# A change to a kernel

A Trainium2 kernel in Tile for eight cores. Each change is traced through the code before it is run; then its result is given, and at the end why.

## The inputs

From the reference program:

~~~python
D_MODEL = 1024
BATCH = 1
SEQ = 256
DEPTH = 2
GRID_W = 64
CTX_LEN = 256
N_MOD = 9
D_FF = 2816
NA_HEADS = 8
NA_HEAD_DIM = 64
NA_WIDTH = NA_HEADS * NA_HEAD_DIM
NA_KH = 8
NA_KW = 16
POOL_WINDOWS = (2, 4, 8, 16)
POOL_GROUPS = len(POOL_WINDOWS)
POOL_WIDTH = D_MODEL - NA_WIDTH
POOL_GROUP_DIM = POOL_WIDTH // POOL_GROUPS
EVEN_IN_WIDTH = 3 * NA_WIDTH + POOL_WIDTH
EVEN_MIX_WIDTH = NA_WIDTH + POOL_WIDTH
CONV_WIDTH = D_MODEL
CONV_K = 3
N_EVEN = (DEPTH + 1) // 2
N_ODD = DEPTH // 2
RMS_EPS = 1e-6
NEG_INF = -1e30
kernel_name = "hybrid_natten_pool_shortconv_dit"
_drawn_inputs = setup_float32
def setup_float32(seed: int = 0) -> dict:
    key = jax.random.key(0)
    ks = jax.random.split(key, 18)
    D = D_MODEL
    def nrm(k, shape, s):
        return jax.random.normal(k, shape, jnp.float32) * s
    return {
        "x": nrm(ks[0], (BATCH, SEQ, D), 1.0),
        "c": nrm(ks[1], (BATCH, D), 1.0),
        "ctx": nrm(ks[2], (BATCH, CTX_LEN, D), 1.0),
        "c_ctx": nrm(ks[3], (D,), 1.0),
        "mod_w": nrm(ks[4], (DEPTH, D, N_MOD * D), 0.5 * D ** -0.5),
        "mod_b": nrm(ks[5], (DEPTH, N_MOD * D), 0.01),
        "norm_g": 1.0 + nrm(ks[6], (DEPTH, 3, D), 0.02),
        "ffn_w13": nrm(ks[7], (DEPTH, 2, D, 2 * D_FF), D ** -0.5),
        "ffn_w2": nrm(ks[8], (DEPTH, 2, D_FF, D), D_FF ** -0.5),
        "even_w_in": nrm(ks[9], (N_EVEN, D, EVEN_IN_WIDTH), D ** -0.5),
        "even_w_out": nrm(ks[10], (N_EVEN, EVEN_MIX_WIDTH, D), EVEN_MIX_WIDTH ** -0.5),
        "na_rpb": nrm(ks[11], (N_EVEN, NA_HEADS, 2 * NA_KH - 1, 2 * NA_KW - 1), 0.1),
        "pool_w": nrm(ks[12], (N_EVEN, POOL_GROUPS, POOL_GROUP_DIM, POOL_GROUP_DIM), POOL_GROUP_DIM ** -0.5),
        "pool_scale": 1.0 + nrm(ks[13], (N_EVEN, POOL_WIDTH), 0.1),
        "conv_w_in": nrm(ks[14], (N_ODD, D, 3 * CONV_WIDTH), D ** -0.5),
        "conv_w": nrm(ks[15], (N_ODD, CONV_K, CONV_WIDTH), CONV_K ** -0.5),
        "conv_w_out": nrm(ks[16], (N_ODD, CONV_WIDTH, D), CONV_WIDTH ** -0.5),
        "final_g": 1.0 + nrm(ks[17], (D,), 0.02),
    }
def setup_float32(seed=0):
    import zlib
    import numpy as np
    out = dict(_drawn_inputs(seed))
    spreads = {}
    factors = {'mod_b': 3.06, 'norm_g': 3.816, 'na_rpb': 8.0, 'final_g': 2.892}
    for name, (base, spread) in spreads.items():
        noise = np.random.default_rng([zlib.crc32(name.encode()), seed]).standard_normal(out[name].shape)
        drawn = base * np.exp(spread * noise) if base else spread * noise
        out[name] = jnp.asarray(drawn.astype(out[name].dtype))
    for name, factor in factors.items():
        out[name] = (out[name] * factor).astype(out[name].dtype)
    return out
def setup_inputs():
    return {k: jnp.asarray(v).astype(jnp.bfloat16) for k, v in setup_float32(0).items()}
~~~

## The kernel

This version passes the check below.

~~~python
import numpy as np
import ml_dtypes
from concourse import bass, mybir
BF = mybir.dt.bfloat16
F32 = mybir.dt.float32
FP = mybir.dt.float16
I32 = mybir.dt.int32
ACT = mybir.ActivationFunctionType
ALU = mybir.AluOpType
AX = mybir.AxisListType
ALL = ("core_a", "core_b", "hbm")
EPS = 1e-6
NEG = -1e30
HID = 352
RA, RB, RC = -3.334410949664985, 4.997395048512424, 0.37551865
MW = [128, 128, 96]
def input_shard_spec():
    return {
        "ffn_w2": (None, None, ALL, None),
        "na_rpb": (None, ALL, None, None),
        "pool_w": (None, ("core_a", "core_b"), "hbm", None),
        "pool_scale": (None, ("core_a", "core_b")),
        "conv_w": (None, None, ALL),
        "conv_w_out": (None, ALL, None),
    }
def _consts():
    ident = np.eye(128, dtype=np.float32)
    anti = ident[::-1]
    sel = np.zeros((128, 16), np.float32)
    sel[np.arange(128), np.arange(128) % 16] = 1.0
    c = np.arange(64)
    start = np.clip(c - 8, 0, 48)
    ok = (c[None, :] >= start[:, None]) & (c[None, :] < start[:, None] + 16)
    m = np.where(ok, 0.0, NEG).astype(np.float32)
    mask = np.zeros((128, 4, 64), np.float32)
    for p in range(128):
        mask[p] = m[63 - (p % 64)][None]
    a = np.zeros((4, 256, 256), np.float32)
    t = np.arange(256)
    for g, w in enumerate((2, 4, 8, 16)):
        lo = np.clip(t - w // 2, 0, 256)
        hi = np.clip(t - w // 2 + w, 0, 256)
        for i in range(256):
            a[g, lo[i]:hi[i], i] = 1.0 / (hi[i] - lo[i])
            a[g, i, i] -= 1.0
    left = np.float64(np.float32(EPS))
    epsm = np.zeros((128, 128), np.float32)
    for p in range(4):
        epsm[p] = np.float32(ml_dtypes.bfloat16(left))
        left -= np.float64(epsm[p, 0])
    base = np.concatenate([ident, anti, sel, epsm, mask.reshape(128, 256)], axis=1)
    return base.astype(ml_dtypes.bfloat16), a.astype(ml_dtypes.bfloat16)
def kernel(tc, ins, outs):
    nc = tc.nc
    out = outs[0]
    V, S, G, T, Q = nc.vector, nc.scalar, nc.gpsimd, nc.tensor, nc.sync
    pid = Q.partition_id()
    base_np, pool_np = _consts()
    base_c = nc.inline_tensor(base_np, name="base_const")
    pool_c = nc.inline_tensor(pool_np, name="pool_const")
    scr = nc.dram_tensor("rpb_scratch", [7, 128], BF)
    with (
        tc.sbuf_pool(name="wp", bufs=1) as wp,
        tc.sbuf_pool(name="mwp", bufs=2) as mwp,
        tc.sbuf_pool(name="cm", bufs=1) as cm,
        tc.sbuf_pool(name="wk", bufs=2) as wk,
        tc.psum_pool(name="ps", bufs=1) as pp,
    ):
        rcv = [cm.tile([128, 1024], BF, name=f"rcv{i}") for i in range(8)]
        hnb = [cm.tile([128, 8, 8, 16], FP, name=f"hn{i}") for i in range(10)]
        mdr = [cm.tile([128, 24, 2], F32, name=f"mdr{i}") for i in range(6)]
        fin = [cm.tile([128, 1024], BF, name=f"fin{i}") for i in range(2)]
        shared = [t[:] for t in rcv + hnb + mdr + fin]
        groups = [list(range(8))]
        engines = {mybir.EngineType.PE, mybir.EngineType.DVE, mybir.EngineType.Activation,
                   mybir.EngineType.Pool, mybir.EngineType.SP}
        with tc.manual_schedule(engines=engines), tc.collective(replica_groups=groups, shared_outs=shared, sems=38) as cc:
            nsem = [0]
            def bcast(dst, src, **kw):
                sem = cc.sems[nsem[0]]
                nsem[0] += 1
                inc = cc.remote_dma_broadcast_einops(dst, src, remote_sem=sem, **kw)
                cc.wait_inc(sem, inc, acquire=[dst])
            def psum(tag, shape, dt=F32):
                return pp.tile(shape, dt, name="ps_" + tag, tag=tag)
            base = cm.tile([128, 656], BF, name="base")
            rowsA = wk.tile([16, 128], BF, name="rowsA", bufs=1)
            S.dma_start(out=base[:], in_=base_c[:])
            Q.dma_start(out=rowsA[0:8, :], in_=ins["c"][0].rearrange("(k p) -> k p", p=128))
            Q.dma_start(out=rowsA[8:16, :], in_=ins["c_ctx"][:].rearrange("(k p) -> k p", p=128))
            ident, anti, sel = base[:, 0:128], base[:, 128:256], base[:, 256:272]
            epsm, maskc = base[:, 272:400], base[:, 400:656]
            mwt = {}
            def load_mw(l, g):
                t = mwp.tile([128, 8, 384], BF, name="mw", tag="mw")
                v = ins["mod_w"][l].rearrange("(k p) n -> p k n", p=128)
                mwt[l, g] = t
                return [Q.dma_start(out=t[:], in_=v[:, :, bass.ds(pid * 384 + 3072 * g, 384)])]
            def after(inst, *loads):
                for load in loads:
                    for d in load():
                        tc.add_manual_dep(
                            d.ins, inst.ins.name,
                            mybir.DependencyInfo(mybir.DependencyClass.Sync, mybir.DependencyReason.DATA),
                            reason="load window")
            load_mw(0, 0)
            xin = wk.tile([64, 1024], BF, name="xin", bufs=1)
            for c4 in range(4):
                src = ins["x"] if c4 < 2 else ins["ctx"]
                Q.dma_start(out=xin[16 * c4:16 * c4 + 16, :],
                            in_=src[0, bass.ds(pid * 16 + 128 * (c4 % 2), 16), :])
            rowsB = wk.tile([128, 128], BF, name="rowsB", bufs=1)
            S.dma_start(out=rowsB[0:72, :], in_=ins["mod_b"][0].rearrange("(k p) -> k p", p=128))
            S.dma_start(out=rowsB[72:120, :], in_=ins["norm_g"].rearrange("l g (k p) -> (l g k) p", p=128))
            S.dma_start(out=rowsB[120:128, :], in_=ins["final_g"][:].rearrange("(k p) -> k p", p=128))
            rowsC = wk.tile([76, 128], BF, name="rowsC", bufs=1)
            S.dma_start(out=rowsC[0:72, :], in_=ins["mod_b"][1].rearrange("(k p) -> k p", p=128))
            S.dma_start(out=rowsC[72:75, :], in_=ins["conv_w"][0])
            S.dma_start(out=rowsC[75:76, :], in_=ins["pool_scale"][:, :])
            rrow = wk.tile([7, 128], BF, name="rrow", bufs=1)
            V.memset(rrow[:], 0.0)
            S.dma_start(out=rrow[:, 48:79], in_=ins["na_rpb"][0, 0, 4:11, :])
            S.dma_start(out=scr[:, :], in_=rrow[:])
            braw = wk.tile([128, 2, 4, 64], BF, name="braw", bufs=1)
            for i in range(2):
                for r2 in range(2):
                    S.dma_start(out=braw[64 * r2:64 * r2 + 64, i],
                                in_=bass.AP(scr, (2 - 2 * i + r2) * 128, [[1, 64], [128, 4], [1, 64]]))
            w13t, w2t = {}, {}
            def load_ffn(l, i):
                t = wp.tile([128, 8, 2 * HID], BF, name=f"w13_{l}{i}")
                v = ins["ffn_w13"][l, i].rearrange("(k p) n -> p k n", p=128)
                u = wp.tile([128, 3, 1024], BF, name=f"w2_{l}{i}")
                w = ins["ffn_w2"][l, i]
                w13t[l, i], w2t[l, i] = t, u
                return (
                    lambda: [Q.dma_start(out=t[:, :, 0:HID], in_=v[:, :, bass.ds(pid * HID, HID)])],
                    lambda: [Q.dma_start(out=t[:, :, HID:2 * HID], in_=v[:, :, bass.ds(pid * HID + 2816, HID)])],
                    lambda: [Q.dma_start(out=u[:, 0:2, :], in_=w[0:256].rearrange("(j p) n -> p j n", p=128)),
                             Q.dma_start(out=u[0:96, 2, :], in_=w[256:352])],
                )
            ldf = {(l, i): load_ffn(l, i) for l in range(2) for i in range(2)}
            ev = ins["even_w_in"][0].rearrange("(k p) n -> p k n", p=128)
            wkq = wp.tile([128, 8, 128], BF, name="wkq")
            wvu = wp.tile([128, 8, 128], BF, name="wvu")
            wcomb = wp.tile([128, 1024], BF, name="wcomb")
            wop = wp.tile([128, 1024], BF, name="wop")
            pq = Q.snap(pid // 2)
            pmat = wp.tile([128, 2, 256], BF, name="pmat")
            pw = wp.tile([64, 128], BF, name="pw")
            def load_kq():
                return [Q.dma_start(out=wkq[:, :, 0:64], in_=ev[:, :, bass.ds(pid * 64 + 512, 64)]),
                        Q.dma_start(out=wkq[:, :, 64:128], in_=ev[:, :, bass.ds(pid * 64, 64)])]
            def load_vu():
                return [Q.dma_start(out=wvu[:, :, 0:64], in_=ev[:, :, bass.ds(pid * 64 + 1024, 64)]),
                        Q.dma_start(out=wvu[:, :, 64:128], in_=ev[:, :, bass.ds(pid * 64 + 1536, 64)])]
            def load_eout():
                return [
                    Q.dma_start(out=pw[:], in_=ins["pool_w"][0, 0]),
                    Q.dma_start(out=wop[:], in_=ins["even_w_out"][0, bass.ds(pq * 128 + 512, 128), :]),
                    Q.dma_start(out=wcomb[0:64, :], in_=ins["even_w_out"][0, bass.ds(pid * 64, 64), :]),
                    Q.dma_start(out=pmat[:],
                                in_=pool_c[bass.ds(pq, 1), :, :].rearrange("o (j p) n -> p (o j) n", p=128)),
                ]
            wcv = wp.tile([128, 8, 3, 128], BF, name="wcv")
            cv = ins["conv_w_in"][0].rearrange("(k p) n -> p k n", p=128)
            wco = wp.tile([128, 1024], BF, name="wco")
            def load_cv(j):
                return lambda: [Q.dma_start(out=wcv[:, :, j, :], in_=cv[:, :, bass.ds(pid * 128 + 1024 * j, 128)])]
            def load_wco():
                return [Q.dma_start(out=wco[:], in_=ins["conv_w_out"][0])]
            ones = cm.tile([128, 128], BF, name="ones")
            V.memset(ones[:], 1.0 / 1024.0)
            one1 = cm.tile([128, 64], BF, name="one1")
            V.memset(one1[:], 1.0)
            pA = psum("m", [128, 16], BF)
            T.transpose(pA[:], rowsA[:], ident[0:16, 0:16])
            scf = cm.tile([128, 8, 2], F32, name="scf")
            S.activation(scf[:].rearrange("p k s -> p s k"), pA[:].rearrange("p (s k) -> p s k", s=2), ACT.Silu)
            sc = cm.tile([128, 8, 2, 2], BF, name="sc")
            V.tensor_copy(sc[:, :, 0, :], scf[:])
            V.tensor_tensor(sc[:, :, 1, :], scf[:], sc[:, :, 0, :], ALU.subtract)
            md = {}
            def mods(l, g):
                t = mwt[l, g]
                pm = psum("m", [128, 3, 2, 2])
                for j in range(3):
                    for k in range(8):
                        T.matmul(pm[:, j], lhsT=t[:, k, j * 128:(j + 1) * 128], rhs=sc[:, k],
                                 start=k == 0, stop=k == 7)
                pay = wk.tile([128, 3, 2], F32, name="mpay", tag="mpay")
                r = V.tensor_reduce(pay[:], pm[:].rearrange("p j h s -> p j s h"), AX.X, ALU.add)
                i = l * 3 + g
                bcast(mdr[i][:], pay[:], repeat="R p j s -> S p (R j) s")
                return r
            def mods_in(l, g):
                i = l * 3 + g
                m = cm.tile([128, 24, 2], F32, name=f"md{i}")
                bsrc = (colB if l == 0 else colC)[:, 24 * g:24 * g + 24]
                V.tensor_tensor(m[:], mdr[i][:], bsrc.unsqueeze(2).to_broadcast([128, 24, 2]), ALU.add)
                n = 2 if (l == 0 and g < 2) else 1
                gs = cm.tile([128, 2, 8], F32, name=f"gs{i}")
                for s in range(n):
                    V.scalar_tensor_tensor(gs[:, s, :], m[:, 8:16, s], 1.0, gcol(l, g), ALU.add, ALU.mult)
                gt = cm.tile([128, 2, 8], F32, name=f"gt{i}")
                for s in range(n):
                    V.tensor_scalar(gt[:, s, :], m[:, 16:24, s], 1.0 if g == 1 else 0.5, None, ALU.mult)
                md[l, g] = (gs, m, gt)
            def bk(ap):
                return ap.unsqueeze(2).to_broadcast([128, 8, 16])
            def rstd(v, n):
                y = wk.tile([128, n], F32, name="ny", tag=f"ny{n}")
                V.tensor_scalar(y[:].bitcast(I32), v.bitcast(I32), -0.5, 1597463007.0, ALU.mult, ALU.add)
                a = wk.tile([128, n], F32, name="na", tag=f"na{n}")
                V.tensor_tensor(a[:], y[:], y[:], ALU.mult)
                h = wk.tile([128, n], F32, name="nb", tag=f"nb{n}")
                V.tensor_tensor(h[:], a[:], v, ALU.mult)
                q = wk.tile([128, n], F32, name="nq", tag=f"nq{n}")
                V.scalar_tensor_tensor(q[:], h[:], RA, h[:], ALU.add, ALU.mult)
                r = wk.tile([128, n], F32, name="nr", tag=f"nr{n}")
                V.scalar_tensor_tensor(r[:], q[:], RB, y[:], ALU.add, ALU.mult)
                return r
            nh = [0]
            nr = [0]
            def a2a(ysb):
                i = nr[0] % 8
                nr[0] += 1
                bcast(rcv[i][:], ysb, rearrange="R (S t) d -> S (R t) d")
                return rcv[i]
            class Chain:
                def __init__(self, rc, x_old, gate, name):
                    self.rc, self.x_old, self.gate, self.name = rc, x_old, gate, name
                def res(self, gcols):
                    ps = psum("s", [128, 8, 16])
                    for k in range(8):
                        T.matmul(ps[:, k, :], lhsT=self.rc[:, k * 128:(k + 1) * 128], rhs=sel, start=True, stop=True)
                    t1 = wk.tile([128, 8, 16], F32, name="t1", tag="t1")
                    V.tensor_tensor(t1[:], ps[:], bk(self.gate), ALU.mult)
                    xn = cm.tile([128, 8, 16], F32, name=self.name)
                    V.tensor_tensor(xn[:], t1[:], self.x_old, ALU.add)
                    sq = wk.tile([128, 8, 16], BF, name="sq", tag="sq")
                    S.activation(sq[:], xn[:], ACT.Square)
                    xg = wk.tile([128, 8, 16], F32, name="xg", tag="xg")
                    V.tensor_tensor(xg[:], xn[:], bk(gcols), ALU.mult)
                    self.x, self.sq, self.xg = xn, sq, xg
                def rnorm(self):
                    st = psum("st", [128, 16])
                    T.matmul(st[:], lhsT=epsm, rhs=one1[:, 0:16], start=True, stop=False)
                    for k in range(8):
                        T.matmul(st[:], lhsT=ones[:], rhs=self.sq[:, k, :], start=False, stop=k == 7)
                    return rstd(st[:], 16)
                def norm(self, shift):
                    r = self.rnorm()
                    xr = wk.tile([128, 8, 16], F32, name="xr", tag="xr")
                    V.tensor_tensor(xr[:], self.xg[:], r[:].unsqueeze(1).to_broadcast([128, 8, 16]), ALU.mult)
                    self.z = wk.tile([128, 8, 16], FP, name="z", tag="z", bufs=4)
                    return V.tensor_tensor(self.z[:], xr[:], bk(shift), ALU.add)
                def send(self):
                    return send_hn(self.z[:])
            def send_hn(z):
                i = nh[0] % 10
                nh[0] += 1
                bcast(hnb[i][:], z, repeat="R p k t -> S p R k t")
                return hnb[i]
            def evict_y(y0, y1):
                ysb = wk.tile([128, 1024], BF, name="ysb", tag="ysb", bufs=3)
                S.copy(ysb[:, 0:512], y0[:])
                e = V.tensor_copy(ysb[:, 512:1024], y1[:])
                return e, a2a(ysb[:])
            def ffn(hn, l, i, fill):
                w13, w2 = w13t[l, i], w2t[l, i]
                def at(n):
                    for f in fill.get(n, ()):
                        f()
                hs = []
                for m in range(3):
                    mp = MW[m]
                    ps = psum(f"ab{m}", [128, 2, 128])
                    for ab in range(2):
                        for k in range(8):
                            T.matmul(ps[0:mp, ab, :], lhsT=w13[:, k, ab * HID + m * 128:ab * HID + m * 128 + mp],
                                     rhs=hn[:, :, k, :], start=k == 0, stop=k == 7)
                        if ab == 0:
                            sa = wk.tile([128, 128], F32, name="sa", tag=f"sa{m}")
                            self_i = S.activation(sa[0:mp, :], ps[0:mp, 0, :], ACT.Silu)
                            if m == 0 and "early" in fill:
                                after(self_i, *fill["early"])
                            at(2 * m)
                    h = wk.tile([128, 128], BF, name="h", tag=f"h{m}")
                    V.tensor_tensor(h[0:mp, :], sa[0:mp, :], ps[0:mp, 1, :], ALU.mult)
                    hs.append(h)
                    at(2 * m + 1)
                ysb = wk.tile([128, 1024], BF, name="ysb", tag="ysb", bufs=3)
                for n in range(2):
                    y = psum(f"y{n}", [128, 512])
                    for m in range(3):
                        mp = MW[m]
                        T.matmul(y[:], lhsT=hs[m][0:mp, :], rhs=w2[0:mp, m, n * 512:(n + 1) * 512],
                                 start=m == 0, stop=m == 2)
                    e = S.copy(ysb[:, n * 512:(n + 1) * 512], y[:])
                    if n == 0:
                        at(6)
                if "evict" in fill:
                    after(e, *fill["evict"])
                return a2a(ysb[:])
            pX = psum("y0", [128, 8, 64], BF)
            for k in range(8):
                T.transpose(pX[:, k, :], xin[:, k * 128:(k + 1) * 128], ident[0:64, 0:64])
            xr4 = cm.tile([128, 4, 8, 16], F32, name="xr4")
            V.tensor_copy(xr4[:].rearrange("p c k t -> p k c t"), pX[:].rearrange("p k (c t) -> p k c t", c=4))
            sq4 = wk.tile([128, 4, 8, 16], BF, name="sq4", bufs=1)
            S.activation(sq4[:], xr4[:], ACT.Square)
            ldf[0, 0][0]()
            mi = mods(0, 0)
            after(mi, ldf[0, 0][1])
            st4 = psum("st", [128, 64])
            T.matmul(st4[:], lhsT=epsm, rhs=one1[:], start=True, stop=False)
            for k in range(8):
                T.matmul(st4[:], lhsT=ones[:], rhs=sq4[:, :, k, :], start=False, stop=k == 7)
            pB = psum("y1", [128, 128], BF)
            T.transpose(pB[:], rowsB[:], ident)
            colB = cm.tile([128, 128], F32, name="colB")
            V.tensor_copy(colB[:, 0:72], pB[:, 0:72])
            V.tensor_scalar(colB[:, 72:128], pB[:, 72:128], RC, None, ALU.mult)
            gcol = lambda l, i: colB[:, 72 + (l * 3 + i) * 8:72 + (l * 3 + i) * 8 + 8]
            fg = colB[:, 120:128]
            r4 = rstd(st4[:], 64)
            xn4 = wk.tile([128, 4, 8, 16], F32, name="xn4", bufs=1)
            V.tensor_tensor(xn4[:], xr4[:],
                            r4[:].rearrange("p (c t) -> p c t", c=4).unsqueeze(2).to_broadcast([128, 4, 8, 16]),
                            ALU.mult)
            hn0 = [None] * 4
            mods_in(0, 0)
            gs, m, _ = md[0, 0]
            for c4 in (2, 3, 0, 1):
                s = c4 // 2
                xg = wk.tile([128, 8, 16], F32, name="xg", tag="xg")
                V.tensor_tensor(xg[:], xn4[:, c4], bk(gs[:, s, :]), ALU.mult)
                z = wk.tile([128, 8, 16], FP, name="z", tag="z", bufs=4)
                zi = V.tensor_tensor(z[:], xg[:], bk(m[:, 0:8, s]), ALU.add)
                if c4 == 2:
                    after(zi, ldf[0, 0][2])
                hn0[c4] = send_hn(z[:])
            xres = [xr4[:, c4] for c4 in range(4)]
            pC = psum("y1", [128, 76], BF)
            T.transpose(pC[:], rowsC[:], ident[0:76, 0:76])
            colC = cm.tile([128, 76], F32, name="colC")
            V.tensor_copy(colC[:], pC[:])
            bias = cm.tile([128, 2, 512], BF, name="bias")
            V.memset(bias[:, :, 256:512], 0.0)
            for i in range(2):
                V.tensor_tensor(bias[:, i, 0:256], braw[:, i].rearrange("p a b -> p (a b)"), maskc, ALU.add)
            ch = [None] * 4
            hn1 = [None] * 4
            def R(c, lg):
                return lambda: ch[c].res(md[lg][0][:, c // 2, :])
            def N(c, lg, *loads):
                return lambda: after(ch[c].norm(md[lg][1][:, 0:8, c // 2]), *loads)
            def start_chain(c, rc, lg, tag):
                ch[c] = Chain(rc, xres[c], md[lg][2][:, c // 2, :], f"{tag}_{c}")
            def fold():
                pP = psum("m", [128, 64], BF)
                T.transpose(pP[:], pw[:], ident[0:64, 0:64])
                pwT = wk.tile([128, 64], BF, name="pwT", bufs=1)
                V.tensor_scalar(pwT[:], pP[:], colC[:, 75:76], None, ALU.mult)
                for n in range(2):
                    pW = psum("m", [128, 512])
                    T.matmul(pW[64:128, :], lhsT=pwT[:], rhs=wop[:, n * 512:(n + 1) * 512], start=True, stop=True)
                    S.copy(wcomb[64:128, n * 512:(n + 1) * 512], pW[64:128, :])
            lm = lambda l, g: (lambda: load_mw(l, g))
            L1 = (0, 1)
            rc = ffn(hn0[2], 0, 0, {"early": [lm(0, 1)], "evict": [load_kq, load_vu]})
            start_chain(2, rc, (0, 0), "x1")
            mods(0, 1)
            rc = ffn(hn0[3], 0, 0, {1: [lambda: mods_in(0, 1)], 5: [R(2, L1)], 6: [N(2, L1)], "evict": [load_eout]})
            start_chain(3, rc, (0, 0), "x1")
            hn1[2] = ch[2].send()
            rc = ffn(hn0[0], 0, 0, {5: [R(3, L1)], 6: [N(3, L1)], "evict": [lm(0, 2), ldf[0, 1][0]]})
            start_chain(0, rc, (0, 0), "x1")
            hn1[3] = ch[3].send()
            rc = ffn(hn0[1], 0, 0, {1: [fold], 5: [R(0, L1)], 6: [N(0, L1, ldf[0, 1][1])]})
            start_chain(1, rc, (0, 0), "x1")
            hn1[0] = ch[0].send()
            S.preload_act_table(ACT.Exp)
            kc = cm.tile([64, 4, 128], FP, name="kc")
            vc = cm.tile([128, 4, 64], FP, name="vc")
            qc = cm.tile([64, 2, 128], FP, name="qc")
            uc = cm.tile([128, 2, 64], FP, name="uc")
            order4 = (2, 3, 0, 1)
            def proj_kq(c, tag):
                ps = psum(tag, [64, 2, 128])
                for j in range(2 if c < 2 else 1):
                    for k in range(8):
                        T.matmul(ps[:, j, :], lhsT=wkq[:, k, 64 * j:64 * j + 64], rhs=hn1[c][:, :, k, :],
                                 start=k == 0, stop=k == 7)
                S.copy(kc[:, c, :], ps[:, 0, :])
                if c < 2:
                    V.tensor_scalar(qc[:, c, :], ps[:, 1, :], 0.125, None, ALU.mult)
            identh = cm.tile([128, 128], FP, name="identh")
            V.tensor_copy(identh[:], ident)
            vut = {}
            def proj_vu(c, tag):
                ps = psum(tag, [128, 128])
                n = 128 if c < 2 else 64
                for k in range(8):
                    T.matmul(ps[0:n, :], lhsT=wvu[:, k, 0:n], rhs=hn1[c][:, :, k, :], start=k == 0, stop=k == 7)
                vut[c] = wk.tile([128, 128], FP, name="vut", tag="vut")
                V.tensor_copy(vut[c][0:n], ps[0:n])
            def trans_vu(c, tag):
                n = 128 if c < 2 else 64
                pv = psum(tag, [128, 128], FP)
                T.transpose(pv[:, 0:n], vut[c][0:n], identh[0:n, 0:n])
                V.tensor_copy(vc[:, c, :], pv[:, 0:64])
                if c < 2:
                    V.tensor_copy(uc[:, c, :], pv[:, 64:128])
            proj_kq(2, "ab0")
            proj_vu(2, "ab1")
            proj_kq(3, "ab0")
            proj_vu(3, "ab1")
            trans_vu(2, "ab2")
            trans_vu(3, "ab2")
            R(1, L1)()
            mods(0, 2)
            N(1, L1, ldf[0, 1][2])()
            hn1[1] = ch[1].send()
            proj_kq(0, "ab0")
            proj_vu(0, "ab1")
            trans_vu(0, "ab2")
            mods_in(0, 2)
            sps = [psum(f"y{i}", [128, 512]) for i in range(2)]
            for i in range(2):
                T.matmul(sps[i][:], lhsT=anti, rhs=bias[:, i, :], start=True, stop=False)
            T.matmul(sps[0][:, 256:512], lhsT=qc[:, 0, :], rhs=kc[:, 2:4].rearrange("p c t -> p (c t)"),
                     start=False, stop=False)
            T.matmul(sps[0][:, 0:128], lhsT=qc[:, 0, :], rhs=kc[:, 0, :], start=False, stop=False)
            proj_kq(1, "ab0")
            T.matmul(sps[0][:, 128:256], lhsT=qc[:, 0, :], rhs=kc[:, 1, :], start=False, stop=True)
            T.matmul(sps[1][:, 256:512], lhsT=qc[:, 1, :], rhs=kc[:, 2:4].rearrange("p c t -> p (c t)"),
                     start=False, stop=False)
            T.matmul(sps[1][:, 0:256], lhsT=qc[:, 1, :], rhs=kc[:, 0:2].rearrange("p c t -> p (c t)"),
                     start=False, stop=True)
            proj_vu(1, "ab1")
            trans_vu(1, "ab0")
            mix = cm.tile([128, 256], BF, name="mix")
            pd = psum("ab2", [128, 256])
            for j in range(2):
                T.matmul(pd[64:128, :], lhsT=uc[:, j, :], rhs=pmat[:, j, :], start=j == 0, stop=j == 1)
            pes, dgs = [], []
            for i in range(2):
                nm = wk.tile([128, 1], F32, name="nm", tag="nm")
                V.reduce_max(nm[:], sps[i][:], AX.X, negate=True)
                pe = wk.tile([128, 512], FP, name="pe", tag="pe")
                sm = wk.tile([128, 1], F32, name="sm", tag="sm")
                S.activation(pe[:], sps[i][:], ACT.Exp, bias=nm[:], scale=1.0, accum_out=sm[:])
                pes.append((pe, sm))
            V.tensor_copy(mix[64:128, :], pd[64:128, :])
            for i in range(2):
                pe, sm = pes[i]
                rs = wk.tile([128, 1], F32, name="rs", tag="rs")
                V.reciprocal(rs[:], sm[:])
                dg = wk.tile([128, 128], FP, name="dg", tag="dg")
                V.tensor_scalar(dg[:], ident, rs[:], None, ALU.mult)
                pt = psum(("m", "ab2")[i], [128, 4, 128])
                for j in range(4):
                    T.matmul(pt[:, j, :], lhsT=pe[:, j * 128:(j + 1) * 128], rhs=dg[:], start=True, stop=True)
                pts = wk.tile([128, 4, 128], FP, name="pts", tag="pts")
                V.tensor_copy(pts[:, 0:2], pt[:, 0:2])
                S.copy(pts[:, 2:4], pt[:, 2:4])
                po = psum(("st", "s")[i], [128, 128])
                for j in range(4):
                    T.matmul(po[0:64, :], lhsT=vc[:, j, :], rhs=pts[:, j, :], start=j == 0, stop=j == 3)
                V.tensor_copy(mix[0:64, i * 128:(i + 1) * 128], po[0:64, :])
                ys = []
                for n in range(2):
                    y = psum(f"ab{n}", [128, 512])
                    T.matmul(y[:], lhsT=mix[:, i * 128:(i + 1) * 128], rhs=wcomb[:, n * 512:(n + 1) * 512],
                             start=True, stop=True)
                    ys.append(y)
                xres[i] = ch[i].x[:]
                e, rc = evict_y(*ys)
                start_chain(i, rc, L1, "x2")
            S.preload_act_table(ACT.Silu)
            after(e, lm(1, 0))
            L = (0, 2)
            hn = [None, None]
            for c in range(2):
                R(c, L)()
                N(c, L)()
                hn[c] = ch[c].send()
            def ffn_stage(l, i, lg, nx, e0, z0, z1):
                for c in range(2):
                    xres[c] = ch[c].x[:]
                rc = ffn(hn[0], l, i, {"evict": e0, 1: [lambda: mods_in(*nx)]})
                start_chain(0, rc, lg, f"x{l}{i}")
                rc = ffn(hn[1], l, i, {5: [R(0, nx)], 6: [N(0, nx, *z0)]})
                start_chain(1, rc, lg, f"x{l}{i}")
                hn[0] = ch[0].send()
                R(1, nx)()
            mods(1, 0)
            ffn_stage(0, 1, (0, 2), (1, 0), ldf[1, 0][0:2], [lm(1, 1)], [])
            mods(1, 1)
            N(1, (1, 0), ldf[1, 0][2])()
            hn[1] = ch[1].send()
            ffn_stage(1, 0, (1, 0), (1, 1), [load_cv(1), load_cv(2), load_cv(0)], [lm(1, 2)], [])
            N(1, (1, 1), load_wco, ldf[1, 1][0])()
            hn[1] = ch[1].send()
            for c in range(2):
                xres[c] = ch[c].x[:]
            zp = cm.tile([128, 258], F32, name="zp")
            V.memset(zp[:, 0:1], 0.0)
            V.memset(zp[:, 257:258], 0.0)
            pj = [psum(f"ab{j}", [128, 2, 128]) for j in range(3)]
            cgs = cm.tile([128, 2, 128], F32, name="cgs")
            tap = lambda j: colC[:, 72 + j:73 + j]
            cb = [cm.tile([128, 128], F32, name=f"cb{c}") for c in range(2)]
            def conv_in(c, js):
                for j in js:
                    for k in range(8):
                        T.matmul(pj[j][:, c, :], lhsT=wcv[:, k, j, :], rhs=hn[c][:, :, k, :],
                                 start=k == 0, stop=k == 7)
            def conv_z(c):
                S.copy(cgs[:, c], pj[1][:, c])
                V.tensor_tensor(zp[:, 1 + 128 * c:129 + 128 * c], cgs[:, c], pj[2][:, c], ALU.mult)
            def conv_ab(c):
                a = wk.tile([128, 128], F32, name="ca", tag="ca")
                V.tensor_scalar(a[:], zp[:, 128 * c:128 * c + 128], tap(0), None, ALU.mult)
                V.scalar_tensor_tensor(cb[c][:], zp[:, 128 * c + 1:128 * c + 129], tap(1), a[:], ALU.mult, ALU.add)
            def conv_out(c):
                d = wk.tile([128, 128], F32, name="cd", tag="cd")
                V.scalar_tensor_tensor(d[:], zp[:, 128 * c + 2:128 * c + 130], tap(2), cb[c][:], ALU.mult, ALU.add)
                e = wk.tile([128, 128], BF, name="ce", tag="ce")
                V.tensor_tensor(e[:], d[:], pj[0][:, c], ALU.mult)
                ys = []
                for n in range(2):
                    y = psum(f"y{n}", [128, 512])
                    T.matmul(y[:], lhsT=e[:], rhs=wco[:, n * 512:(n + 1) * 512], start=True, stop=True)
                    ys.append(y)
                return evict_y(*ys)
            conv_in(0, (1, 2, 0))
            conv_z(0)
            conv_ab(0)
            mods(1, 2)
            conv_in(1, (1, 2))
            conv_z(1)
            conv_in(1, (0,))
            for c in range(2):
                e, rc = conv_out(c)
                start_chain(c, rc, (1, 1), "x5")
                if c == 0:
                    conv_ab(1)
            after(e, ldf[1, 1][1], ldf[1, 1][2])
            mods_in(1, 2)
            L = (1, 2)
            for c in range(2):
                R(c, L)()
                N(c, L)()
                hn[c] = ch[c].send()
            for c in range(2):
                xres[c] = ch[c].x[:]
            def final(c):
                r = ch[c].rnorm()
                z = wk.tile([128, 8, 16], BF, name="zo", tag="zo")
                V.tensor_tensor(z[:], ch[c].xg[:], r[:].unsqueeze(1).to_broadcast([128, 8, 16]), ALU.mult)
                pf = psum("m", [16, 8, 128], BF)
                for k in range(8):
                    T.transpose(pf[:, k, :], z[:, k, :], ident)
                pay = wk.tile([16, 1024], BF, name="fpay", tag="fpay")
                V.tensor_copy(pay[:], pf[:].rearrange("t k p -> t (k p)"))
                return pay
            def gather(c, pay):
                bcast(fin[c][:], pay[:], repeat="R t d -> S (R t) d")
                Q.dma_start(out=out[0, 128 * c:128 * c + 128, :], in_=fin[c][:])
            pays = [None, None]
            def final0():
                pays[0] = final(0)
            rc = ffn(hn[0], 1, 1, {})
            start_chain(0, rc, (1, 2), "x6")
            rc = ffn(hn[1], 1, 1, {5: [lambda: ch[0].res(fg)], 6: [final0]})
            start_chain(1, rc, (1, 2), "x6")
            gather(0, pays[0])
            ch[1].res(fg)
            gather(1, final(1))
~~~

## The check

Each version is built for the chip and then run in the instruction-level simulator with its race detector on. The run must end, and the outputs must be finite and agree with the reference within bounds. A version can fail by a data race, a semaphore race, a deadlock, NaN or inf, wrong values, a read of memory that it has not written, or a refusal by the build. The simulator fills memory that was never written with NaN and refuses most reads of bytes that still belong to an earlier tile. Tile gives a tile its slot at its first write; tiles of one tag take their slots in the order in which the code first writes them, while other ready work may be reordered; a deadlock over slots is found when the kernel is built. The race detector takes semaphore waits and drains, with what follows from them, as order. Queue order serves between TensorE's matmuls and transposes, except in the row-tile case below; on another engine it does not order a compute instruction's write after an earlier compute instruction's read, whatever the distance. It also counts as data races, when nothing orders them, two engines on one PSUM bank and 32-partition quadrant, reads included; two matmuls from different row tiles of one tiling mode into one bank and quadrant; and two Pool instructions in which different Q7 cores both read or both write the same 16 partitions, the cores being counted from each operand's start partition. A wait on an engine's compute instruction covers its earlier compute instructions. Most reads of SBUF or PSUM bytes last written under another tensor's name are refused, padding included.

## Change 1, to the kernel above

~~~diff
--- before.py
+++ after.py
@@ -83,11 +83,18 @@
                 cc.wait_inc(sem, inc, acquire=[dst])
             def psum(tag, shape, dt=F32):
                 return pp.tile(shape, dt, name="ps_" + tag, tag=tag)
+            S.preload_act_table(ACT.Silu)
             base = cm.tile([128, 656], BF, name="base")
+            S.dma_start(out=base[:], in_=base_c[:])
             rowsA = wk.tile([16, 128], BF, name="rowsA", bufs=1)
-            S.dma_start(out=base[:], in_=base_c[:])
             Q.dma_start(out=rowsA[0:8, :], in_=ins["c"][0].rearrange("(k p) -> k p", p=128))
             Q.dma_start(out=rowsA[8:16, :], in_=ins["c_ctx"][:].rearrange("(k p) -> k p", p=128))
+            xin = wk.tile([64, 1024], BF, name="xin", bufs=1)
+            xpid = S.partition_id()
+            for c4 in range(4):
+                src, eng, r = (ins["x"], S, xpid) if c4 < 2 else (ins["ctx"], Q, pid)
+                eng.dma_start(out=xin[16 * c4:16 * c4 + 16, :],
+                              in_=src[0, bass.ds(r * 16 + 128 * (c4 % 2), 16), :])
             ident, anti, sel = base[:, 0:128], base[:, 128:256], base[:, 256:272]
             epsm, maskc = base[:, 272:400], base[:, 400:656]
             mwt = {}
@@ -104,28 +111,10 @@
                             mybir.DependencyInfo(mybir.DependencyClass.Sync, mybir.DependencyReason.DATA),
                             reason="load window")
             load_mw(0, 0)
-            xin = wk.tile([64, 1024], BF, name="xin", bufs=1)
-            for c4 in range(4):
-                src = ins["x"] if c4 < 2 else ins["ctx"]
-                Q.dma_start(out=xin[16 * c4:16 * c4 + 16, :],
-                            in_=src[0, bass.ds(pid * 16 + 128 * (c4 % 2), 16), :])
             rowsB = wk.tile([128, 128], BF, name="rowsB", bufs=1)
             S.dma_start(out=rowsB[0:72, :], in_=ins["mod_b"][0].rearrange("(k p) -> k p", p=128))
             S.dma_start(out=rowsB[72:120, :], in_=ins["norm_g"].rearrange("l g (k p) -> (l g k) p", p=128))
             S.dma_start(out=rowsB[120:128, :], in_=ins["final_g"][:].rearrange("(k p) -> k p", p=128))
-            rowsC = wk.tile([76, 128], BF, name="rowsC", bufs=1)
-            S.dma_start(out=rowsC[0:72, :], in_=ins["mod_b"][1].rearrange("(k p) -> k p", p=128))
-            S.dma_start(out=rowsC[72:75, :], in_=ins["conv_w"][0])
-            S.dma_start(out=rowsC[75:76, :], in_=ins["pool_scale"][:, :])
-            rrow = wk.tile([7, 128], BF, name="rrow", bufs=1)
-            V.memset(rrow[:], 0.0)
-            S.dma_start(out=rrow[:, 48:79], in_=ins["na_rpb"][0, 0, 4:11, :])
-            S.dma_start(out=scr[:, :], in_=rrow[:])
-            braw = wk.tile([128, 2, 4, 64], BF, name="braw", bufs=1)
-            for i in range(2):
-                for r2 in range(2):
-                    S.dma_start(out=braw[64 * r2:64 * r2 + 64, i],
-                                in_=bass.AP(scr, (2 - 2 * i + r2) * 128, [[1, 64], [128, 4], [1, 64]]))
             w13t, w2t = {}, {}
             def load_ffn(l, i):
                 t = wp.tile([128, 8, 2 * HID], BF, name=f"w13_{l}{i}")
@@ -181,6 +170,10 @@
             V.tensor_copy(sc[:, :, 0, :], scf[:])
             V.tensor_tensor(sc[:, :, 1, :], scf[:], sc[:, :, 0, :], ALU.subtract)
             md = {}
+            def warm(n):
+                w = psum("w", [128, 512])
+                for _ in range(n):
+                    T.matmul(w[:], lhsT=ident, rhs=base[:, 0:512], start=True, stop=True)
             def mods(l, g):
                 t = mwt[l, g]
                 pm = psum("m", [128, 3, 2, 2])
@@ -231,11 +224,13 @@
                 def __init__(self, rc, x_old, gate, name):
                     self.rc, self.x_old, self.gate, self.name = rc, x_old, gate, name
                 def res(self, gcols):
-                    ps = psum("s", [128, 8, 16])
+                    ss = psum("s", [128, 256])
+                    ps, self.st = ss[:, 0:128].rearrange("p (k t) -> p k t", k=8), ss[:, 128:144]
                     for k in range(8):
                         T.matmul(ps[:, k, :], lhsT=self.rc[:, k * 128:(k + 1) * 128], rhs=sel, start=True, stop=True)
+                    T.matmul(self.st, lhsT=epsm, rhs=one1[:, 0:16], start=True, stop=False)
                     t1 = wk.tile([128, 8, 16], F32, name="t1", tag="t1")
-                    V.tensor_tensor(t1[:], ps[:], bk(self.gate), ALU.mult)
+                    V.tensor_tensor(t1[:], ps, bk(self.gate), ALU.mult)
                     xn = cm.tile([128, 8, 16], F32, name=self.name)
                     V.tensor_tensor(xn[:], t1[:], self.x_old, ALU.add)
                     sq = wk.tile([128, 8, 16], BF, name="sq", tag="sq")
@@ -244,11 +239,9 @@
                     V.tensor_tensor(xg[:], xn[:], bk(gcols), ALU.mult)
                     self.x, self.sq, self.xg = xn, sq, xg
                 def rnorm(self):
-                    st = psum("st", [128, 16])
-                    T.matmul(st[:], lhsT=epsm, rhs=one1[:, 0:16], start=True, stop=False)
                     for k in range(8):
-                        T.matmul(st[:], lhsT=ones[:], rhs=self.sq[:, k, :], start=False, stop=k == 7)
-                    return rstd(st[:], 16)
+                        T.matmul(self.st, lhsT=ones[:], rhs=self.sq[:, k, :], start=False, stop=k == 7)
+                    return rstd(self.st, 16)
                 def norm(self, shift):
                     r = self.rnorm()
                     xr = wk.tile([128, 8, 16], F32, name="xr", tag="xr")
@@ -281,11 +274,11 @@
                             T.matmul(ps[0:mp, ab, :], lhsT=w13[:, k, ab * HID + m * 128:ab * HID + m * 128 + mp],
                                      rhs=hn[:, :, k, :], start=k == 0, stop=k == 7)
                         if ab == 0:
-                            sa = wk.tile([128, 128], F32, name="sa", tag=f"sa{m}")
-                            self_i = S.activation(sa[0:mp, :], ps[0:mp, 0, :], ACT.Silu)
-                            if m == 0 and "early" in fill:
-                                after(self_i, *fill["early"])
                             at(2 * m)
+                    sa = wk.tile([128, 128], F32, name="sa", tag=f"sa{m}")
+                    si = S.activation(sa[0:mp, :], ps[0:mp, 0, :], ACT.Silu)
+                    if m == 0 and "early" in fill:
+                        after(si, *fill["early"])
                     h = wk.tile([128, 128], BF, name="h", tag=f"h{m}")
                     V.tensor_tensor(h[0:mp, :], sa[0:mp, :], ps[0:mp, 1, :], ALU.mult)
                     hs.append(h)
@@ -310,10 +303,23 @@
             V.tensor_copy(xr4[:].rearrange("p c k t -> p k c t"), pX[:].rearrange("p k (c t) -> p k c t", c=4))
             sq4 = wk.tile([128, 4, 8, 16], BF, name="sq4", bufs=1)
             S.activation(sq4[:], xr4[:], ACT.Square)
+            rowsC = wk.tile([76, 128], BF, name="rowsC", bufs=1)
+            S.dma_start(out=rowsC[0:72, :], in_=ins["mod_b"][1].rearrange("(k p) -> k p", p=128))
+            S.dma_start(out=rowsC[72:75, :], in_=ins["conv_w"][0])
+            S.dma_start(out=rowsC[75:76, :], in_=ins["pool_scale"][:, :])
+            rrow = wk.tile([7, 128], BF, name="rrow", bufs=1)
+            V.memset(rrow[:], 0.0)
+            S.dma_start(out=rrow[:, 48:79], in_=ins["na_rpb"][0, 0, 4:11, :])
+            S.dma_start(out=scr[:, :], in_=rrow[:])
             ldf[0, 0][0]()
             mi = mods(0, 0)
             after(mi, ldf[0, 0][1])
-            st4 = psum("st", [128, 64])
+            braw = wk.tile([128, 2, 4, 64], BF, name="braw", bufs=1)
+            for i in range(2):
+                for r2 in range(2):
+                    Q.dma_start(out=braw[64 * r2:64 * r2 + 64, i],
+                                in_=bass.AP(scr, (2 - 2 * i + r2) * 128, [[1, 64], [128, 4], [1, 64]]))
+            st4 = psum("s", [128, 64])
             T.matmul(st4[:], lhsT=epsm, rhs=one1[:], start=True, stop=False)
             for k in range(8):
                 T.matmul(st4[:], lhsT=ones[:], rhs=sq4[:, :, k, :], start=False, stop=k == 7)
@@ -466,7 +472,7 @@
                 pts = wk.tile([128, 4, 128], FP, name="pts", tag="pts")
                 V.tensor_copy(pts[:, 0:2], pt[:, 0:2])
                 S.copy(pts[:, 2:4], pt[:, 2:4])
-                po = psum(("st", "s")[i], [128, 128])
+                po = psum(("s", "w")[i], [128, 128])
                 for j in range(4):
                     T.matmul(po[0:64, :], lhsT=vc[:, j, :], rhs=pts[:, j, :], start=j == 0, stop=j == 3)
                 V.tensor_copy(mix[0:64, i * 128:(i + 1) * 128], po[0:64, :])
~~~

### Trace

1. Hunks in order.
 - Hunk 1 adds `S.preload_act_table(ACT.Silu)`. It moves the `xin` loads before `load_mw(0, 0)`, with x on S through `xpid = S.partition_id()` and ctx on Q.
 - Hunk 2 removes the old `xin`, `rowsC`, `rrow`, `scr` and `braw` code.
 - Hunk 3 defines `warm`, which names PSUM tag "w".
 - Hunks 4 and 5 make `res` allocate `ss` [128, 256] in tag "s", with `ps` in columns 0:128 and `self.st` in 128:144. The eps matmul moves into `res`, and tag "st" goes from `rnorm`.
 - Hunk 6 puts each `sa` Silu after both ab groups.
 - Hunk 7 places `rowsC`, `rrow` and `scr` after `sq4`, puts the `braw` loads on Q after `mods(0, 0)`, and moves `st4` to tag "s".
 - Hunk 8 changes the `po` tags to ("s", "w").

2. PSUM count. The old tags were m, s, st, ab0, ab1, ab2, y0 and y1, eight banks at bufs=1. The new ones are m, s, w, ab0, ab1, ab2, y0 and y1. `warm` is never called, so "w" is written only by `po` at i=1. `ss` takes 256 × 4 = 1024 bytes of one 2 KiB bank. Eight banks fit.

3. Do the loads of `xin` cover all bytes before the transposes? For c4 = 0 and 1, S writes partitions 0-15 and 16-31 from x rows r*16 and r*16+128. For c4 = 2 and 3, Q writes 32-47 and 48-63 from ctx. The last core has r = 7, so rows run to 7*16+128+15 = 255, within 256. Each queue gets an offset from its own engine's partition id. `xin` is a Tile tile, so the `T.transpose(pX[:, k, :], xin[...])` instructions wait for all four DMAs. The inputs x and ctx are absent from `input_shard_spec`, so they are whole. Nothing is left unwritten.

4. Does the scratch path keep its order, now that S writes `scr` and Q reads it? The chain is `V.memset(rrow[:], 0.0)`, S DMA into `rrow[:, 48:79]`, S DMA `scr` from `rrow`, Q DMA `braw` from `bass.AP(scr, ...)`. The Trainium skill's DMA page says that two DMAs on one queue are not ordered and that the completion semaphore is needed. So the passing version, with both on S, already needed a tracked wait through the `scr` tensor, since queue order does not serve the detector there. The trace writes `scr[:, :]` before any `braw` load in code order, so the same tensor dependency applies to Q. The tensor and patterns are unchanged: the largest start row is 3, rows reach 6, and 6*128+126 = 894 is below 896. The wait on `scr` closes it.

5. Can that wait close a cycle? Q runs rowsA, ctx, `load_mw`, `ldf[0,0][0]`, `ldf[0,0][1]` (held on the `mi` reduce), then four `braw` loads. S runs base, x, rowsB, the `scf` Silu, the `sq4` Square, then rowsC, rrow and scr. `scf` needs `pA`, from rowsA and base, both issued early. `sq4` needs `xr4`, from `pX` and `xin`, also early. The rrow DMA needs a V memset that follows the `xr4` copy. `mi` needs `mwt[0,0]` and `sc`, both upstream. Nothing on S before `scr` waits on a Q load after `ldf[0,0][1]`. No cycle forms.

6. First uses of the moved tiles. `pC` transposes `rowsC` after the `hn0` sends, later than its DMAs. All of `rowsC` rows 0-75 are written by 72+3+1 rows. `braw` is first read in the `bias` loop, later still. `colC` is first read in `fold` and `mods_in(1, ...)`, after its copy.

7. The shared bank in `res`: do the start flags spoil anything? Eight matmuls write `ps[:, k, :]`, each start=True, stop=True. The PSUM page says a first matmul clears the bits of the whole bank and not the data, so finished columns keep their values. Then `T.matmul(self.st, lhsT=epsm, ..., start=True, stop=False)` clears the bits again and sets those of columns 128-143. The `rnorm` matmuls are start=False, so they add to eps as long as no other start=True enters bank "s" in between.

8. Is there such an entry? Pairs in code order are: R(2) at 5 and N(2) at 6 of the second ffn, with only y0 matmuls between; R(3), N(3) and R(0), N(0) alike; R(1), `mods(0, 2)` (tag m), N(1). In `ffn_stage`, R(0) at 5 and N(0) at 6, then R(1) at the end, with `mods(1, 1)` in tag m or nothing before N(1). After attention and after conv, R and N are adjacent for each c. At the end, `ch[0].res(fg)` at 5 and `final0` at 6, then `ch[1].res(fg)` and `final(1)`. No second "s" tile is first written between a `res` and its `rnorm`, so neither the sum nor the single slot is disturbed.

9. Other users of "s". `st4` is read by `rstd(st4[:], 64)` long before the first R. `po` at i=0 comes after N(1, L1) has read `self.st` through `rstd`, and its copy to `mix` precedes the next R(0, L). Each slot is freed by an instruction earlier in code order, so no wait points forward.

10. Does V's read of `ps` meet TensorE in the same bank? The eps matmul is written before `t1`; Tile serialises same-bank pairs of different engines within a tensor, so `t1` waits for it. The next TensorE writes in that bank read `self.sq`, made by S from `xn`, which follows `t1`. `rstd` reads the bank on V after the eighth matmul. The next tile's write waits for the release. The bank is read while the st group lacks its stop; the Trainium skill allows a synchronised read in mid group, and the columns read belong to closed groups.

11. Operand forms. `ps` and `self.st` are access patterns, so `ps[:, k, :]`, `bk`, and `v.bitcast(I32)` in `rstd` take four-byte data at byte 512 of the row, aligned. `t1` has one tensor input in PSUM, and `h` likewise one beside SBUF `a`.

12. Silu move. S now reads `ps[0:mp, 0, :]` after the ab=1 matmuls. V's multiply reads `sa`, so it follows S in bank ab{m}; the two never overlap. `at(2 * m)` holds no entries for 0, 2 or 4 in any fill. The early load `lm(0, 1)` hangs on the later Silu, which depends on `w13` and `hn` only, loaded before. `sa` is written before `h` reads it over the same 96 or 128 rows.

13. Attention. `po` at i=1 goes to "w", a bank nobody else writes, with j=0 start=True. `pt` stays in m and ab2. The freed "st" has no remaining user: `rnorm`, `st4` and `po` are all rewritten.

14. Preload: the later functions are Silu, Square and copies until the Exp preload, as before; a table load changes no tile. `warm` reads only `base` and would be legal, but does not run.

15. Weighing. No fault emerged. The riskiest new accesses are the open st group beside `ps` in bank "s", closed by the order of the eps matmul after the eight `ps` matmuls and before `t1`, and the Q read of `scr`, closed by the tensor dependency. What remains uncertain is a builder or simulator check on open groups that the printed lines do not show. The forecast is that the version passes.

Verdict before the run: it passes the check (chance of passing: 84 in 100).

### Result

The version passed the check.

## Why change 1 passed

A near version read memory that it had not written, or went out of bounds:

~~~text
concourse.bass_interp.WorkerFailure: Worker process crashed during simulation: 1 (exit code 1), 2 (exit code 1), 3 (exit code 1), 4 (exit code 1), 5 (exit code 1), 6 (exit code 1), 7 (exit code 1), 8 (exit code 1)
Worker 1 raised ValueError: xin_148: access pattern [[16384, 2], [1, 16384]] at element offset 0, with 2-byte elements, spans bytes [0, 32768) of each partition, counted from the tensor's first byte there, but the tensor's bytes there are [0, 2048). On trn2 a run past the end does not wrap into the next partition: it lands on whatever is allocated after the tensor in the same one. Keep the access inside the tensor, or allocate one tensor that covers the whole range
[cut]
~~~

From that version to this one:

~~~diff
--- before.py
+++ after.py
@@ -91,7 +91,9 @@
             Q.dma_start(out=rowsA[8:16, :], in_=ins["c_ctx"][:].rearrange("(k p) -> k p", p=128))
             xin = wk.tile([64, 1024], BF, name="xin", bufs=1)
-            for i, n in enumerate(("x", "ctx")):
-                Q.dma_start(out=xin[32 * i:32 * i + 32, :].rearrange("(c t) d -> c t d", c=2),
-                            in_=ins[n][0].rearrange("(c q) d -> c q d", c=2)[:, bass.ds(pid * 16, 16), :])
+            xpid = S.partition_id()
+            for c4 in range(4):
+                src, eng, r = (ins["x"], S, xpid) if c4 < 2 else (ins["ctx"], Q, pid)
+                eng.dma_start(out=xin[16 * c4:16 * c4 + 16, :],
+                              in_=src[0, bass.ds(r * 16 + 128 * (c4 % 2), 16), :])
             ident, anti, sel = base[:, 0:128], base[:, 128:256], base[:, 256:272]
             epsm, maskc = base[:, 272:400], base[:, 400:656]
~~~

The place where it could most easily have broken is the new `xin` load. The destination `xin[16 * c4:16 * c4 + 16, :]` is a plain slice in which dim 0 steps single rows of 1024 elements. Four such DMAs fill partitions 0-15, 16-31, 32-47 and 48-63.

The near version merged these into two DMAs with `xin[32 * i:32 * i + 32, :].rearrange("(c t) d -> c t d", c=2)`. That puts the step over 16 partitions in dim 0 and the partition index `t` in a later dim. The message reports `[[16384, 2], [1, 16384]]`: 16384 = 16 × 1024 elements, so each run is 32768 bytes against the tensor's 2048 per partition. The SBUF and DMA pages of the Trainium skill state the same rule: partitions come from dim 0 alone, and later steps run on inside one partition. Message and pages agree. The split into four transfers, with the blocking done by the loop, prevents the fault.

A second risk is the shared bank in `res`. The eps matmul with `start=True` is issued after the eight `ps[:, k, :]` matmuls, so it clears only bits of finished columns and leaves their data. No later `start=True` enters that bank before `rnorm` ends.

On a chip. No chip run of this version is shown, and a pass in the simulator leaves that open.

The trace in hindsight. The forecast was right. Step 3 decided the load: it counted four slices over partitions 0-63 and rows up to 255, which recounts correctly (7*16+128+15). It tested coverage and did not test the partition-step rule that the near version broke, although the slices it listed obey that rule. Steps 7 and 8 close the bank shared by `ps` and `self.st`. Step 11 is wrong in a detail: only `self.st`, which `rstd` takes as `v`, starts at byte 512 of its row. The view `ps` starts at byte 0, and `bk` is applied only to SBUF columns such as `self.gate`. All of these are four-byte data at aligned addresses, so the step's conclusion stands. The result settles the doubt of step 15 about a builder or simulator check on open groups: none fired in this run.

To carry over. When SBUF loads are merged or split, check that each DMA's SBUF side takes its partitions from dim 0 alone. When an accumulator joins another tile's PSUM bank, check that no later `start=True` falls inside its open group.
